# A change to a kernel

A Trainium2 kernel in raw Bass. Each change is traced through the code before it is run; then its result is given, and at the end why.

## The inputs

From the reference program:

~~~python
D_MODEL = 1024
BATCH = 1
SEQ = 512
DEPTH = 2
GRID_W = 64
CTX_LEN = 256
ATTN_HEADS = 4
ATTN_HEAD_DIM = 64
ATTN_V_DIM = 2 * ATTN_HEAD_DIM
ATTN_WIDTH = ATTN_HEADS * ATTN_V_DIM
QK_WIDTH = ATTN_HEADS * 2 * ATTN_HEAD_DIM
POOL_WINDOWS = (2, 4, 8, 16)
POOL_WIDTH = D_MODEL // 4
POOL_GROUP = POOL_WIDTH // len(POOL_WINDOWS)
CONV_WIDTH = D_MODEL // 4
CONV_KERNEL = 31
CONV_PAD = CONV_KERNEL // 2
MIX_WIDTH = ATTN_WIDTH + POOL_WIDTH + CONV_WIDTH
IN_WIDTH = 2 * QK_WIDTH + ATTN_WIDTH + POOL_WIDTH + 2 * CONV_WIDTH
SPLITS = (QK_WIDTH, 2 * QK_WIDTH, 2 * QK_WIDTH + ATTN_WIDTH,
          2 * QK_WIDTH + ATTN_WIDTH + POOL_WIDTH,
          2 * QK_WIDTH + ATTN_WIDTH + POOL_WIDTH + CONV_WIDTH)
FFN_HIDDEN = ((8 * D_MODEL + 3 * 256 - 1) // (3 * 256)) * 256
ROPE_THETA = 10000.0
EPS = 1e-6
BLOCK_Q = 128
DEPTH_2 = 1
V_HEAD_DIM = 128
QK_NOPE_DIM = 128
QK_ROPE_DIM = 64
Q_LORA_RANK = 256
KV_LORA_RANK = 256
MLA_HEADS = D_MODEL // (2 * V_HEAD_DIM)
def setup_inputs(seed=0):
    out = dict(first_inputs(seed))
    for name, value in second_inputs(seed + 1).items():
        if name != "x":
            out[name + "_2"] = value
    return out
def setup_inputs(seed=0):
    import zlib
    import numpy as np
    out = dict(_drawn_inputs(seed))
    spreads = {}
    factors = {'b_mod': 3.061,
     'norm1_g': 8.0,
     'q_norm_g': 8.0,
     'k_norm_g': 8.0,
     'lambda_q1': 6.71,
     'lambda_k1': 8.0,
     'lambda_q2': 27.064,
     'lambda_k2': 2.846,
     'subln_g': 46.277,
     'pool_scale': 8.0,
     'conv_dw_b': 64.0,
     'conv_ln_g': 64.0,
     'conv_ln_b': 64.0,
     'norm2_g': 6.446,
     'ctx_2': 6.376,
     'c_ctx_2': 2.701,
     'b_mod_2': 2.929,
     'g_norm_mix_2': 4.187,
     'g_norm_ffn_2': 16.298,
     'g_q_norm_2': 24.841,
     'w_uq_2': 3.503,
     'g_kv_norm_2': 24.499,
     'lb_fwd_2': 8.0,
     'lb_bwd_2': 8.0,
     'g_hgrn_norm_2': 44.445}
    for name, (base, spread) in spreads.items():
        noise = np.random.default_rng([zlib.crc32(name.encode()), seed]).standard_normal(out[name].shape)
        drawn = base * np.exp(spread * noise) if base else spread * noise
        out[name] = __import__('jax').numpy.asarray(drawn.astype(out[name].dtype))
    for name, factor in factors.items():
        out[name] = (out[name] * factor).astype(out[name].dtype)
    return out
~~~

## The kernel

This version passes the check below. Parts that the changes do not touch are left out, as marked.

~~~python
import math
from contextlib import ExitStack
import numpy as np
import concourse.bass as bass
from concourse import mybir
F32 = mybir.dt.float32
F32R = mybir.dt.float32r
I32 = mybir.dt.int32
ALU = mybir.AluOpType
ACT = mybir.ActivationFunctionType
AXX = mybir.AxisListType.X
P = 128
D = 1024
KD = D // P
# ... lines 15 to 32 left out
CHUNK = 64
# ... lines 34 to 36 left out
A_N1, A_N2, A_SUB, A_PS, A_DWB, A_LNG, A_LNB = 0, 16, 32, 34, 38, 42, 46
A_GM, A_GF, A_GQ, A_GKV, A_LBF, A_LBB, A_GHN, A_GFIN = 50, 58, 66, 68, 70, 78, 86, 87
A_C, A_CC, A_C2, A_CC2, A_ROWS = 95, 103, 111, 119, 127
B_DW, B_QG, B_KG = 0, 124, 126
C_ID, C_ONE, C_BLK, C_SWA, C_SWB, C_MF, C_MB, C_INVI, C_INVE, C_EPS, C_N = (
    0, 128, 256, 384, 512, 640, 768, 896, 898, 930, 932)
def constants():
# ... lines 44 to 53 left out
    for t in range(2):
        for half in range(2):
            w = WINDOWS[2 * t + half]
            rows = slice(64 * half, 64 * half + 64)
            c[rows, C_INVI + t] = np.float32(1.0 / w)
            left = [min(w, j + w - w // 2) for j in range(WPAD)]
            right = [min(w, WPAD - j + w // 2) for j in range(WPAD)]
            c[rows, C_INVE + 16 * t:C_INVE + 16 * t + 16] = (w / np.array(left + right)).astype(np.float32)
# ... lines 62 to 78 left out
def program(nc, a, out, layers=3):
# ... lines 80 to 102 left out
    mods_first = [(0, j) for j in range(8)]
# ... lines 104 to 114 left out
    mod_order = mods_first + [m for n, m in straight if n < base_ffn[0]]
# ... lines 116 to 118 left out
    mod_at = {m: i for i, m in enumerate(mod_order)}
    def mod_both(m):
        return m[0] == 0 or m[1] < 8
    mod_block = {m: n for n, m in straight}
    mod_ops = [0]
    for m in mod_order:
        mod_ops.append(mod_ops[-1] + (0 if m in mods_first else 2 * KD if mod_both(m) else KD))
    FFN_MODS = {0: 8, GROUPS[0]: 8 + GROUPS[0], HID // P - GROUPS[3]: MODN - GROUPS[3]}
    w_mod = [a["w_mod"][0], a["w_mod"][1], a["w_mod_2"][0]]
    b_mod = [a["b_mod"][0], a["b_mod"][1], a["b_mod_2"][0]]
# ... lines 129 to 150 left out
    with ctx:
        def sb(name, shape, dt=F32, scope=ctx):
            return scope.enter_context(nc.sbuf_tensor(name, shape, dt))
        def sem(name):
            return ctx.enter_context(nc.semaphore(name))
# ... lines 156 to 160 left out
        cond = sb("cond", [P, 2, KD, 2])
# ... lines 162 to 167 left out
        mod_bias = sb("mod_bias", [P, 2, 256])
# ... lines 169 to 177 left out
        mod_w = sb("mod_w", [P, 2, 2048])
# ... lines 179 to 197 left out
        with ExitStack() as s:
            l_square = sb("l_square", [P, 2, TOK], F32, s)
            l_root = sb("l_root", [P, 2, TOK], F32, s)
            l_tmp = sb("l_tmp", [P, TOK], F32, s)
        with ExitStack() as s:
            qk_sq = sb("qk_sq", [P, 2, TOK], F32, s)
            qk_g = sb("qk_g", [P, 2, LAT], F32, s)
            qk_cos = sb("qk_cos", [P, 2, LAT], F32, s)
            qk_wide = sb("qk_wide", [P, 2, TOK // P, 2, DH], F32, s)
            qk_sin = sb("qk_sin", [P, LAT], F32, s)
        with ExitStack() as s:
            y_out = sb("y_out", [P, LAT // P, D], F32, s)
        h_lo = sb("h_lo", [P, KD, TOK], F32R)
        with ExitStack() as s:
            vec_a = sb("vec_a", [P, P], F32, s)
# ... lines 213 to 218 stand in the diff
            xg = sb("xg", [P, 2, TOK], F32, s)
            hid_hi = sb("hid_hi", [P, GROUPS[0], TOK], F32R, s)
            hid_lo = sb("hid_lo", [P, GROUPS[0], TOK], F32R, s)
        with ExitStack() as s:
            qk = sb("qk", [P, 8, TOK], F32, s)
            v_nat = sb("v_nat", [P, TOK // P, 512], F32, s)
            u_pool = sb("u_pool", [P, 2, POOL_W], F32, s)
            u_conv = sb("u_conv", [P, 2, CONV_W], F32, s)
            with ExitStack() as s2:
                conv_acc = sb("conv_acc", [P, 2, CONV_W - 2 * PAD], F32, s2)
        with ExitStack() as s:
            cq = sb("cq", [P, 2, LAT], F32, s)
            ckv = sb("ckv", [P, 2, TOK], F32, s)
            kpe = sb("kpe", [P, TOK], F32, s)
            hq = sb("hq", [P, HEADS, LAT], F32, s)
# ... lines 234 to 236 left out
        mod_flat = mod_w[:, :, :].rearrange("p s n -> p (s n)")
# ... lines 238 to 240 left out
        ctx2_in = mod_w[:, 0, :].rearrange("p (t d) -> p t d", d=D)
        w_ukv = mod_w[:, 0, :].rearrange("p (k n) -> p k n", k=2)
        o_mla = mod_w[:, 1, :].rearrange("p (h t) -> p h t", h=HEADS)
        w_uq = f_back[:, 0:1536].rearrange("p (k n) -> p k n", k=2)
        mix_out = f_back[:, 1536:2560].rearrange("p (s t) -> p s t", s=2)
        v_l = v_h
        mix_sq = [cq[:, 0, :], cq[:, 1, :], ckv[:, 0, 0:LAT], ckv[:, 1, 0:LAT]]
        def g_part(at, size):
            return g_buf[:, at:at + size]
        g_sum, g_tail, g_l, g_n = (g_part(TOK * k, TOK) for k in range(4))
        g_q1, g_q2, g_k = (g_part(4 * TOK + LAT * k, LAT) for k in range(3))
        g_state = g_part(4 * TOK + 3 * LAT, 1024)
        g_decay, g_ref, g_last = (g_part(4 * TOK + 3 * LAT + 1024 + 16 * k, NCH) for k in range(3))
        g_mask = rot[:, 0, :]
        ffn_sg = xg
        ffn_h = sq
        ps = ctx.enter_context(nc.psum_tensor("ps", [P, 4096], F32))
        ident = const[:, C_ID:C_ID + P]
        ones = const[:, C_ONE:C_ONE + P]
        eps = const[:, C_EPS:C_EPS + 1]
        const_in, vec_in, x_in_done, rot_in = sem("const_in"), sem("vec_in"), sem("x_in_done"), sem("rot_in")
# ... lines 262 to 267 stand in the diff
        w_landed = [sem("w_landed0"), sem("w_landed1")]
        hi_ready, lo_ready, gemm_done = sem("hi_ready"), sem("lo_ready"), sem("gemm_done")
        psum_free = [sem("psum_free0"), sem("psum_free1")]
        n_sq, n_ss, n_std, n_xg, n_hi, n_h = (sem("n_sq"), sem("n_ss"), sem("n_std"), sem("n_xg"), sem("n_hi"),
                                              sem("n_h"))
        n_added, n_spread, n_turned = sem("n_added"), sem("n_spread"), sem("n_turned")
        conv_sg = sem("conv_sg")
        p_ctx = sem("p_ctx")
        p_sq, p_gain, p_ss, p_std, p_inv, p_spread, p_turned, p_swap, p_cos, p_sin, p_rot, p_done = (
            sem("p_sq"), sem("p_gain"), sem("p_ss"), sem("p_std"), sem("p_inv"), sem("p_spread"), sem("p_turned"),
            sem("p_swap"), sem("p_cos"), sem("p_sin"), sem("p_rot"), sem("p_done"))
        at_s, at_max, at_exp, at_a = sem("at_s"), sem("at_max"), sem("at_exp"), sem("at_a")
        at_t, at_copied, at_pv, at_saved = sem("at_t"), sem("at_copied"), sem("at_pv"), sem("at_saved")
        pad_ready, pool_ready = sem("pad_ready"), sem("pool_ready")
        m_sq, m_ss, m_std, m_o, m_hi, m_lo = (sem("m_sq"), sem("m_ss"), sem("m_std"), sem("m_o"), sem("m_hi"),
                                              sem("m_lo"))
# ... lines 284 to 313 left out
        def mod_part(ring, part, both):
            if part and both:
                return mod_ctx[:, ring, :]
            return mod_w[:, ring, 1024 * part:1024 * part + 256]
        MOD_AT = 1792
        def mod_save(copy, n):
            ms = mods_with.get(n, [])
            if ms:
                l, j = ms[0]
                at = 2048 * (n % 2) + MOD_AT
                copy(modc[:, l % 2, 2 * j:2 * (j + len(ms)), :],
                     ps[:, at:at + 4 * len(ms)].rearrange("p (e c) -> p e c", c=2)).then_inc(mod_saved, len(ms))
        def f_base(l, g0):
            return l * (HID // P) + g0
        ED = 2 * HEADS
        XT_STEPS = 12
        q_scale = 1.0 / math.sqrt(192)
# ... lines 331 to 362 stand in the diff
                        sp.wait_ge(gemm_done, base_in[before[0]])
                cols = slice(256 * j, 256 * j + 256)
                sp.dma_start(mod_w[:, i % 2, :].rearrange("p (k n) -> p k n", n=256),
                             w_mod[l][:, cols].rearrange("(k p) n -> p k n", p=P)).then_inc(mod_landed[i % 2], 16)
                sp.dma_start(mod_bias[0:1, i % 2, :], b_mod[l][cols].rearrange("(o n) -> o n", o=1)
                             ).then_inc(mod_landed[i % 2], 16)
            def load_in(l, b):
                n = base_in[l] + b
                s = n % 2
                if n >= 2:
                    sp.wait_ge(lo_ready, n - 1)
                w = in_width(l, b)
                to = raw[:, s, 0:KD * w].rearrange("p (k n) -> p k n", n=w)
                pieces = in_pieces(l, b)
                at = 0
                for first, width in pieces:
                    src = w_in[l][:, first:first + width].rearrange("(k p) n -> p k n", p=P)
                    if len(pieces) == 2:
                        sp.dma_start(to[:, :, at:at + width], src).then_inc(w_landed[s], 16)
                    else:
                        sp.dma_start(to[:, 0:4, :], src[:, 0:4, :]).then_inc(w_landed[s], 16)
                        sp.dma_start(to[:, 4:8, :], src[:, 4:8, :]).then_inc(w_landed[s], 16)
                    at += width
            def load_cols(n, s, weights, cols, k):
                sp.wait_ge(lo_ready, n - 1)
                to = raw[:, s, 0:k * 256].rearrange("p (k n) -> p k n", n=256)
# ... lines 389 to 401 stand in the diff
                    if b < n_in[l] and (l > 0 or b >= 2):
                        load_in(l, b)
                    for m in mods_with.get(base_in[l] + b - 1, []):
                        load_mod(m)
                if l < 2:
                    if l == 0:
                        sp.wait_ge(pad_ready, 1)
                    else:
                        sp.wait_ge(pw_ps, 2 * l)
                    for g in range(4):
                        half = 64 * (g % 2)
                        sp.dma_start(pool_wt[half:half + 64, g // 2, half:half + 64], a["pool_w"][l][g]).then_inc(pw_in, 16)
                for b in range(2):
                    load_cols(base_out[l] + b, b, w_out[l], slice(256 * b, 256 * b + 256), KD)
                if l == 1 and layers == 3:
                    sp.wait_ge(gemm_done, base_in[1] + 10)
                    sp.dma_start(ctx2_in, a["ctx_2"][0].rearrange("(t p) d -> p t d", p=P)).then_inc(ctx2_landed, 16)
                for m in mods_with.get(base_out[l], []):
                    load_mod(m)
# ... lines 421 to 431 left out
                for b in range(1, 4):
                    for m in mods_with.get(base_out[l] + b, []):
                        load_mod(m)
                if l == 1 and layers == 3:
                    sp.wait_ge(xt_done, XT_STEPS + 4)
                for b_up, b_down, g0, g in ffn_blocks(l):
                    with sp.Fori(0, g // 2) as i:
                        for s in range(2):
# ... lines 440 to 442 left out
                            for half, weights in ((0, w_gate[l]), (128, w_up[l])):
                                sp.dma_start(to[:, :, half:half + 128],
                                             weights[:, cols].rearrange("(k p) n -> p k n", p=P)
                                             ).then_inc(w_landed[s], 16)
                        if ffn_mods(l, g0):
                            j = FFN_MODS[g0]
                            sp.wait_ge(gemm_done, i * 2 + b_up)
                            for s in range(2):
                                cols = bass.ds(i * 512 + 256 * (j + s), 256)
                                sp.dma_start(mod_w[:, s, :].rearrange("p (k n) -> p k n", n=256),
                                             w_mod[l + 1][:, cols].rearrange("(k p) n -> p k n", p=P)
                                             ).then_inc(mod_landed[s], 16)
                                sp.dma_start(mod_bias[0:1, s, :], b_mod[l + 1][cols].rearrange("(o n) -> o n", o=1)
                                             ).then_inc(mod_landed[s], 16)
# ... lines 457 to 468 left out
        def token_columns(pe, at, square, tiles, first, last):
            for j in range(tiles):
                ins = pe.matmul(ps[:, at + j:at + j + 1], square[:, P * j:P * j + P], ones[:, 0:1],
# ... lines 472 to 493 left out
        def attention_pe(pe, l, scores, values):
            us, nc_ = units[l], comps[l]
            def score(u, c):
# ... lines 497 to 502 left out
                for k0, kw in pieces:
                    for j, (q, keys) in enumerate(terms):
# ... lines 505 to 586 left out
        def attention_dve(dve, l, link, background):
# ... lines 588 to 601 left out
            for u, v in enumerate(us):
# ... lines 603 to 617 left out
        def conv_tap(engine, l, t, k, done):
# ... lines 619 to 621 left out
            if k == 0:
                b = col_a[:, A_DWB + 2 * l + t:A_DWB + 2 * l + t + 1]
# ... lines 624 to 655 left out
        def last_layer_pe(pe, products, products_nat, block_ready):
# ... lines 657 to 666 left out
            for h in range(HEADS):
                for d in range(2):
# ... lines 669 to 675 left out
                    half = CHUNK // 2
                    early, late = (0, half) if d == 0 else (half, 0)
                    for c in range(NCH_LAT):
                        row = CHUNK * (c % 2)
                        for q0, k0, kw in ((late, 0, CHUNK), (early, early, half)):
                            q = CHUNK * c + q0
                            ins = pe.matmul(ps[row + k0:row + k0 + kw, 3072 + q:3072 + q + half],
                                            g_k[:, CHUNK * c + k0:CHUNK * c + k0 + kw], g_q2[:, q:q + half],
# ... lines 684 to 686 left out
                    for c in ORDER[d][:-1]:
                        rows = slice(CHUNK * (c % 2), CHUNK * (c % 2) + CHUNK)
                        ins = pe.matmul(ps[:, state_at(c):state_at(c) + P], g_n[rows, P * (c // 2):P * (c // 2) + P],
                                        v_h[rows, c // 2, P * h:P * h + P], start=True, stop=True)
# ... lines 691 to 706 left out
            for i, width in enumerate((LAT, TOK)):
# ... lines 708 to 714 left out
            for i, width in enumerate((LAT, TOK)):
# ... lines 716 to 754 left out
            def scores(u, c):
                half = slice(64 * (u["h"] % 2), 64 * (u["h"] % 2) + 64)
                return [(q_nope[:, u["h"], u["q"]:u["q"] + P], lambda k0, kw: k_nope[:, u["h"], k0:k0 + kw]),
                        (q_rope[half, u["h"] // 2, u["q"]:u["q"] + P], lambda k0, kw: kpe[half, k0:k0 + kw])]
# ... lines 759 to 767 left out
        def last_layer_act(act, next_hi, split_hi):
# ... lines 769 to 813 left out
            for i, (src, width, count) in enumerate(((cq, LAT, 256), (ckv, TOK, 256))):
# ... lines 815 to 850 left out
        def last_layer_dve(dve, link):
            for d, r in enumerate((A_LBF, A_LBB)):
# ... lines 853 to 876 left out
            for h in range(HEADS):
                for d in range(2):
# ... lines 879 to 908 left out
                    for j, c in enumerate(ORDER[d][:-1]):
# ... lines 910 to 919 left out
            for i, (src, width, gain) in enumerate(((cq, LAT, A_GQ), (ckv, TOK, A_GKV))):
# ... lines 921 to 924 left out
            for i, (src, width, gain) in enumerate(((cq, LAT, A_GQ), (ckv, TOK, A_GKV))):
# ... lines 926 to 950 left out
            for h in range(HEADS):
                dve.wait_ge(m_turned, 8 + h + 1)
                dve.scalar_tensor_tensor(hq[:, h, :], hq[:, h, :], col_a[:, A_GHN:A_GHN + 1], ps[:, 512 * h:512 * h + LAT],
# ... lines 954 to 964 left out
        def _(pool):
            def split_lo(n, s, floats):
                pool.wait_ge(hi_ready, n + 1)
                pool.tensor_tensor(w_lo[:, s, 0:floats], raw[:, s, 0:floats], w_hi[:, s, 0:floats].bitcast(F32),
                                   ALU.subtract).then_inc(lo_ready, 1)
            steps = [0]
            def link(ins):
                steps[0] += 1
                ins.then_inc(pool_step, 1)
                pool.wait_ge(pool_step, steps[0])
            pool.memset(mod_bias[:, :, :], 0.0).then_inc(bias_clear, 1)
            pool.memset(pool_wt[:, :, :], 0.0).then_inc(pad_ready, 1)
            for l in range(layers):
                for b in range(2):
                    split_lo(base_in[l] + b, b, block_floats(base_in[l] + b))
# ... lines 980 to 985 stand in the diff
                    pool.memset(u_conv[:, :, :], 0.0).then_inc(pad_ready, 1)
                if l == 2:
                    pool.wait_ge(p_rot, 16)
                    link(pool.memset(g_mask, 1.0))
                    pool.memset(g_mask.rearrange("p (c t) -> p c t", t=CHUNK)[:, :, 0:1], 0.0).then_inc(mask_ready, 1)
                    pool.wait_ge(mod_saved, len(mod_at))
                    for d in range(2):
                        pool.memset(g_masked[:, d, :], 0.0).then_inc(mask_ready, 1)
                for b in range(2, n_in[l]):
                    split_lo(base_in[l] + b, b % 2, block_floats(base_in[l] + b))
                for b in range(2):
                    split_lo(base_out[l] + b, b, KD * 256)
                if l < 2:
                    pool.wait_ge(rot_in, 16)
                    for i in range(8):
# ... lines 1001 to 1016 left out
                    for first, length in ((POOL_LAT, LAT), (POOL_CTX, CTX))[:len(parts[l])]:
                        for buf, rows in ((win_s, slice(0, 64)), (win_t, slice(64, 128))):
                            for side, at in ((0, first), (8, first + length - WPAD)):
                                edge = buf[rows, :, at:at + WPAD]
                                fac = const[rows, C_INVE:C_INVE + 32].rearrange("p (t e) -> p t e", t=2)
# ... lines 1022 to 1037 left out
        def _(act):
# ... lines 1039 to 1064 left out
            def last_blocks(ni, n0):
                for b in range(4):
                    next_hi(n0 + b)
                    if b >= 1:
                        squares_of_block(ni, n0, b - 1)
                squares_of_block(ni, n0, 3)
            def norm(ni):
                T = norm_tokens(ni)
                act.wait_ge(n_ss, ni + 1)
                act.activation(n_root[:, 0:T // P], ps[:, 0:T // P], ACT.Sqrt, bias=eps, scale=1.0 / D).then_inc(n_std, 1)
                if ni == 6:
                    return
                l, which = ni // 2, ni % 2
                for m in range(KD):
                    act.wait_ge(n_xg, KD * ni + m + 1)
                    for c, (t0, tw) in enumerate(spans(T)):
# ... lines 1081 to 1086 stand in the diff
                    act.activation(cond[:, k, :, c], col_a[:, r:r + KD], ACT.Silu).then_inc(cond_ready, 1)
            act.wait_ge(lam_sum, 1)
            act.activation(lam_exp[:, :], ps[:, 3072:3076], ACT.Exp).then_inc(lam_e, 1)
            for l in range(layers):
                T = tok_all[l]
                if l == 0:
                    act.wait_ge(x_ready, XT_STEPS)
                    for m in range(KD):
                        norm_square(0, m)
                    for n in range(2):
                        split_hi(n, n, block_floats(n))
                norm(2 * l)
                if l == 2:
                    last_layer_act(act, next_hi, split_hi)
                else:
                    for b in range(10):
# ... lines 1103 to 1115 left out
                    def qk_square(i):
# ... lines 1117 to 1125 left out
                        gain = col_b[:, (B_QG if i < 4 else B_KG) + l:(B_QG if i < 4 else B_KG) + l + 1]
# ... lines 1127 to 1155 left out
                    for t in range(2):
                        act.wait_ge(pw_ps, 2 * l + t + 1)
                        act.activation(h_hi[:, 4 + t, 0:T], ps[:, 1024 * (t + 1):1024 * (t + 1) + T], ACT.Copy,
                                       scale=col_a[:, A_PS + 2 * l + t:A_PS + 2 * l + t + 1]).then_inc(m_hi, 1)
# ... lines 1160 to 1181 left out
                    for t in range(2):
                        act.wait_ge(c_yn, 2 * l + t + 1)
                        k = 2 * l + t
                        for t0, tw in parts[l]:
                            at = t0 + (PAD if t0 else 0)
                            ins = act.activation(mix_f[:, t, t0:t0 + tw], conv_acc[:, t, at:at + tw], ACT.Silu,
                                                 bias=col_a[:, A_LNB + k:A_LNB + k + 1],
                                                 scale=col_a[:, A_LNG + k:A_LNG + k + 1])
# ... lines 1190 to 1221 left out
        def _(dve):
# ... lines 1223 to 1227 left out
            def mod_step(m, before):
                if m:
                    dve.wait_ge(mod_sum, mod_at[m] + 1)
# ... lines 1231 to 1241 left out
            def norm_add(ni, m):
                T = norm_tokens(ni)
                dve.wait_ge(n_sq, KD * ni + m + 1)
                if m >= 2:
                    dve.wait_ge(n_added, (KD - 1) * ni + m - 1)
                dve.tensor_tensor(n_acc[:, 0:T], n_acc[:, 0:T], sq[:, m % 2, 0:T], ALU.add).then_inc(n_added, 1)
            def add_block(ni, b):
                for m in (2 * b, 2 * b + 1):
                    if m:
                        norm_add(ni, m)
            def norm(ni, gain, mods_needed):
# ... lines 1253 to 1267 left out
                def low(m):
                    dve.wait_ge(n_hi, KD * ni + m + 1)
                    for c, (t0, tw) in enumerate(spans(T)):
# ... lines 1271 to 1274 left out
                for m in range(KD):
# ... lines 1276 to 1281 left out
                    for c, (t0, tw) in enumerate(spans(T)):
# ... lines 1283 to 1291 left out
            def mod_multiply(layer, both, ring, landed, base):
                dve.wait_ge(mod_landed[ring], landed)
                for step in range(2 * KD if both else KD):
                    part = 1 - step % 2 if both else step % 2
                    tile = step // 2 if both else KD // 2 * part + step // 2
                    c = part if both else 0
                    w, to = mod_w[:, ring, 256 * tile:256 * tile + 256], mod_part(ring, part, both)
                    by = cond[:, layer // 2, tile, c:c + 1]
                    if step >= 2:
                        dve.wait_ge(mod_mul, base + (step - 1))
                    elif step == 1 and both:
                        dve.wait_ge(mod_mul, base + 1)
                    if step >= 2:
                        ins = dve.scalar_tensor_tensor(to, w, by, to, ALU.mult, ALU.add)
                    elif both or step == 0:
                        ins = dve.scalar_tensor_tensor(to, w, by, mod_bias[:, ring, :], ALU.mult, ALU.add)
                    else:
                        ins = dve.tensor_scalar(to, w, by, None, ALU.mult)
                    ins.then_inc(mod_mul, 1)
# ... lines 1311 to 1317 stand in the diff
                    for c, (t0, tw) in enumerate(sp_):
                        xt = x[:, bass.ds(pair * 4 + (2 * s + t), 1), t0:t0 + tw].squeeze(1)
                        gate = modc_flat[:, bass.ds(pair * 8 + (96 * (l % 2) + 2 * (chunk + 2 * s + t) + c), 1)]
                        at = 2048 * s + 1024 * t + t0
                        ins = dve.scalar_tensor_tensor(xt, ps[:, at:at + tw], gate, xt, ALU.mult, ALU.add)
                ins.then_inc(psum_free[s], 1)
            dve.wait_ge(vec_t, 1)
            dve.tensor_copy(col_a[:, :], ps[:, 2048:2048 + A_ROWS]).then_inc(cols_ready, 1)
            dve.wait_ge(vec_t, 2)
            dve.tensor_copy(col_b[:, :], ps[:, 2560:2560 + P]).then_inc(cols_ready, 1)
            dve.wait_ge(vec_t, 3)
            dve.tensor_copy(col_c[:, :], ps[0:64, 3072:3080]).then_inc(cols_ready, 1)
            dve.wait_ge(cols_ready, 3)
            for k in range(2):
                dve.tensor_tensor(lam_prod[:, 2 * k:2 * k + 2], col_c[:, 4 * k:4 * k + 2], col_c[:, 4 * k + 2:4 * k + 4],
                                  ALU.mult).then_inc(lam_mul, 1)
            for l in range(2):
                dve.tensor_scalar(gsub[:, l:l + 1], col_a[:, A_SUB + l:A_SUB + l + 1], 1.0 - LAMBDA_INIT[l], None, ALU.mult)
            for s in range(XT_STEPS):
                tt, half = s // 2, s % 2
                dve.wait_ge(xt_done, s + 1)
                dve.tensor_copy(x[:, 4 * half:4 * half + 4, tt * P:(tt + 1) * P],
                                ps[:, 512 * (s % 4):512 * (s % 4) + 512].rearrange("p (k t) -> p k t", t=P)
                                ).then_inc(x_ready, 1)
            dve.wait_ge(lam_e, 1)
# ... lines 1343 to 1355 stand in the diff
                else:
                    for b in range(10):
                        n = base_in[l] + b
                        bank = 2048 * (n % 2)
                        mods_multiply(n)
                        if b < 4:
                            continue
                        dve.wait_ge(gemm_done, n + 1)
                        if b >= 8:
                            dve.wait_ge(conv_sg, 2 * l + b - 7)
                        mod_save(dve.tensor_copy, n)
                        if b < 6:
                            ins = dve.tensor_copy(v_nat[:, :, 256 * (b - 4):256 * (b - 3)],
                                                  ps[:, bank:bank + 1536].rearrange("p (t n) -> p t n", n=256))
                        elif b < 8:
                            dve.wait_ge(pad_ready, 2 * l + 2)
# ... lines 1372 to 1406 left out
                    def window_means():
                        dve.wait_ge(pool_ready, l + 1)
                        for t in range(2):
                            for win, rows in ((win_s, slice(0, 64)), (win_t, slice(64, 128))):
                                for t0, tw in parts[l]:
                                    at = POOL_CTX if t0 else POOL_LAT
                                    u = u_pool[rows, t, at:at + tw]
                                    ins = dve.scalar_tensor_tensor(u, win[rows, t, at:at + tw],
                                                                   const[rows, C_INVI + t:C_INVI + t + 1], u,
# ... lines 1416 to 1421 left out
                    if l == 1 and layers == 3:
                        for s in range(4):
                            tt, half = s // 2, s % 2
                            dve.wait_ge(xt_done, XT_STEPS + s + 1)
                            dve.tensor_copy(x[:, 4 * half:4 * half + 4, LAT + tt * P:LAT + (tt + 1) * P],
# ... lines 1427 to 1440 left out
                    for t in range(2):
                        dve.wait_ge(m_hi, 8 * l + 1 + t)
                        dve.scalar_tensor_tensor(h_lo[:, 4 + t, 0:T], ps[:, 1024 * (t + 1):1024 * (t + 1) + T],
                                                 col_a[:, A_PS + 2 * l + t:A_PS + 2 * l + t + 1],
# ... lines 1445 to 1471 left out
                        dve.tensor_tensor(h_lo[:, 6 + t, 0:T], mix_f[:, t, 0:T], h_hi[:, 6 + t, 0:T].bitcast(F32),
                                          ALU.subtract).then_inc(m_lo, 1)
                for b in range(4):
                    if b >= 1:
                        mods_multiply(base_out[l] + b)
                    dve.wait_ge(gemm_done, base_out[l] + b + 1)
                    mod_save(dve.tensor_copy, base_out[l] + b)
                    add_to_x(b // 2, base_out[l] + b % 2, b % 2, l, 16, parts[l])
                    if b >= 1:
                        add_block(2 * l + 1, b - 1)
                add_block(2 * l + 1, 3)
                norm(2 * l + 1, (A_N2, A_N2 + 8, A_GF)[l], (24, 48, 72)[l])
                for b_up, b_down, g0, g in ffn_blocks(l):
                    with dve.Fori(0, g // 2) as i:
                        for s in range(2):
                            f = i * 2 + (f_base(l, g0) + s)
# ... lines 1488 to 1494 stand in the diff
                                dve.tensor_copy(modc_lat[:, bass.ds(i * 4 + (48 * ((l + 1) % 2) + 2 * (j + s)), 2), :],
                                                ps[:, 2048 * s + MOD_AT:2048 * s + MOD_AT + 2].unsqueeze(2)
                                                ).then_inc(mod_saved, 1)
                            dve.tensor_tensor(ffn_h[:, s, 0:T], ffn_sg[:, s, 0:T], ps[:, 2048 * s + 1024:2048 * s + 1024 + T],
                                              ALU.mult).then_inc(psum_free[s], 1)
                            dve.wait_ge(f_hi, f + 1)
                            tile = bass.ds(i * 2 + s, 1)
                            dve.tensor_tensor(hid_lo[:, tile, 0:T], ffn_h[:, s:s + 1, 0:T],
                                              hid_hi[:, tile, 0:T].bitcast(F32), ALU.subtract).then_inc(f_lo, 1)
                    if g0 + g < HID // P:
                        with dve.Fori(0, 2) as i:
                            for s in range(2):
                                add_to_x(i, b_down + s, s, l, 40, parts[l])
                        continue
                    for b in range(4):
# ... lines 1510 to 1512 left out
                    add_block(2 * l + 2, 3)
            if layers == 3:
                norm(6, A_GFIN, 0)
        @block.tensor
        def _(pe):
            def mod_step(m, before):
                if before:
                    pe.wait_ge(mod_copied, mod_at[before] + 1)
                    for e in range(2):
                        ins = pe.matmul(ps[:, 3840 + 2 * e:3842 + 2 * e], mod_row[:, mod_at[before] % 2, P * e:P * e + P],
                                        ident[0:2, 0:2], start=True, stop=True)
                    if not m:
                        ins.then_inc(mod_cols, 1)
                if m:
                    l, j = m
# ... lines 1528 to 1538 stand in the diff
                    mod_step(m, before)
            def norm(ni, next_block):
                pe.wait_ge(psum_free[0], next_block // 2) if next_block else None
                T = norm_tokens(ni)
                pe.wait_ge(n_added, (KD - 1) * (ni + 1))
                token_columns(pe, 0, n_acc, T // P, True, True).then_inc(n_ss, 1)
                pe.wait_ge(psum_free[1], next_block // 2) if next_block else None
                pe.wait_ge(n_spread, ni + 1)
                for j in range(T // P):
                    ins = pe.transpose(ps[:, RSTD_AT + P * j:RSTD_AT + P * j + P], n_wide[:, j, :], ident)
                ins.then_inc(n_turned, 1)
            def mod_part_sum(s, k, ring, both):
                at = 2048 * s + MOD_AT + 4 * k
                for e in range(2):
                    for part in range(2):
                        to = at + 2 * e + part if both else at + e
                        ins = pe.matmul(ps[:, to:to + 1], mod_part(ring, part, both)[:, P * e:P * e + P], ones[:, 0:1],
                                        start=(both or part == 0), stop=(both or part == 1))
                return ins
            def mods_sum(n):
# ... lines 1559 to 1561 left out
                def run():
                    for k, m in enumerate(ms):
                        pe.wait_ge(mod_mul, mod_ops[mod_at[m] + 1])
                        ins = mod_part_sum(n % 2, k, mod_at[m] % 2, mod_both(m))
# ... lines 1566 to 1569 left out
            def products(s, k_tiles, width, sp_, hi, lo, k_ready=None, then=None, order=None):
                wh, wl = views(s, k_tiles, width)
                for t in range((width + P - 1) // P):
                    cols = slice(t * P, min(width, t * P + P))
                    m = cols.stop - cols.start
                    for at_k, k in enumerate(order or range(k_tiles)):
                        if t == 0 and k_ready:
                            k_ready(at_k)
                        for j, (w, v) in enumerate(((wh, hi), (wh, lo), (wl, hi))):
# ... lines 1579 to 1585 left out
            def products_nat(s, width, tiles, then=None):
                wh, wl = views(s, KD, width)
                for t in range(tiles):
                    rows = slice(t * P, t * P + P)
                    for k in range(KD):
                        for j, (w, v) in enumerate(((wh, h_hi), (wh, h_lo), (wl, h_hi))):
                            ins = pe.matmul(ps[:, 2048 * s + width * t:2048 * s + width * (t + 1)], v[:, k, rows],
# ... lines 1593 to 1601 left out
            pe.wait_ge(vec_in, 16 * vec_dmas)
            pe.transpose(ps[:, 2048:2048 + A_ROWS], vec_a[0:A_ROWS, :], ident[0:A_ROWS, 0:A_ROWS]).then_inc(vec_t, 1)
            pe.transpose(ps[:, 2560:2560 + P], vec_b[:, :], ident).then_inc(vec_t, 1)
            pe.transpose(ps[0:64, 3072:3080], vec_c[:, :], ident[0:8, 0:8]).then_inc(vec_t, 1)
            pe.wait_ge(x_in_done, 32)
            for s in range(XT_STEPS):
                tt, half = s // 2, s % 2
                if s >= 4:
                    pe.wait_ge(x_ready, s - 3)
                for k in range(4):
                    f = (4 * half + k) * P
# ... lines 1613 to 1615 left out
            pe.matmul(ps[:, 3072:3076], ones[0:64, :], lam_prod[:, :], start=True, stop=True).then_inc(lam_sum, 1)
            pe.wait_ge(cond_ready, 4)
            mod_list(mods_first)
            for l in range(layers):
# ... lines 1620 to 1623 left out
                else:
# ... lines 1625 to 1690 left out
                    for t in range(2):
                        ins = over(ones, lambda t0, tw: conv_acc[:, t, t0 + (PAD if t0 else 0):t0 + (PAD if t0 else 0) + tw],
# ... lines 1693 to 1723 left out
                for b_up, b_down, g0, g in ffn_blocks(l):
                    def mods_at(i, s):
                        def run():
                            m = mod_at[l + 1, FFN_MODS[g0]]
                            pe.wait_ge(mod_mul, i * (2 * KD) + (mod_ops[m] + (s + 1) * KD))
# ... lines 1729 to 1756 left out
_INS = ["x", "c", "ctx", "c_ctx", "w_mod", "b_mod", "norm1_g", "w_in", "q_norm_g", "k_norm_g", "lambda_q1", "lambda_k1",
        "lambda_q2", "lambda_k2", "subln_g", "pool_w", "pool_scale", "conv_dw_w", "conv_dw_b", "conv_ln_g", "conv_ln_b",
        "w_out", "norm2_g", "w_ffn_in", "w_ffn_out", "c_2", "ctx_2", "c_ctx_2", "w_mod_2", "b_mod_2", "g_norm_mix_2",
        "g_norm_ffn_2", "w_in_2", "g_q_norm_2", "w_uq_2", "g_kv_norm_2", "w_ukv_2", "lb_fwd_2", "lb_bwd_2",
        "g_hgrn_norm_2", "w_out_2", "w_gate_2", "w_up_2", "w_down_2", "g_final_2"]
# ... lines 1762 to 1776 left out
~~~

## The check

Each version is built for the chip and then run in the instruction-level simulator with its race detector on. The run must end, and the outputs must be finite and agree with the reference within bounds. A version can fail by a data race, a semaphore race, a deadlock, NaN or inf, wrong values, a read of memory that it has not written, or a refusal by the build. The simulator fills memory that was never written with NaN and refuses most reads of bytes that still belong to an earlier tile.

## Change 1, to the kernel above

~~~diff
--- before.py
+++ after.py
@@ -213,6 +213,9 @@
             vec_b = sb("vec_b", [P, P], F32, s)
             vec_c = sb("vec_c", [8, 64], F32, s)
             x_in = sb("x_in", [P, TOK // P, D], F32, s)
+            mod_w0 = sb("mod_w0", [P, 2, 2048], F32, s)
+            mod_bias0 = sb("mod_bias0", [1, 2048], F32, s)
+        first_w = [mod_w[:, 0, :], mod_w[:, 1, :], mod_w0[:, 0, :], mod_w0[:, 1, :]]
         with ExitStack() as s:
             sq = sb("sq", [P, 2, TOK], F32, s)
             n_wide = sb("n_wide", [P, TOK // P, P], F32, s)
@@ -262,6 +265,8 @@
         vec_t, cols_ready, cond_ready = sem("vec_t"), sem("cols_ready"), sem("cond_ready")
         lam_mul, lam_sum, lam_e = sem("lam_mul"), sem("lam_sum"), sem("lam_e")
         xt_done, x_ready = sem("xt_done"), sem("x_ready")
+        first_landed = [sem(f"first_landed{k}") for k in range(4)]
+        first_bias = sem("first_bias")
         mod_landed = [sem("mod_landed0"), sem("mod_landed1")]
         mod_sum, mod_copied, mod_cols = sem("mod_sum"), sem("mod_copied"), sem("mod_cols")
         mod_saved, mod_mul, bias_clear = sem("mod_saved"), sem("mod_mul"), sem("bias_clear")
@@ -331,32 +336,21 @@
         @block.sync
         def _(sp):
             sp.dma_start(const[:, :], a["const"]).then_inc(const_in, 16)
-            rows = [("norm1_g", A_N1, 16), ("norm2_g", A_N2, 16), ("subln_g", A_SUB, 2), ("pool_scale", A_PS, 4),
-                    ("conv_dw_b", A_DWB, 4), ("conv_ln_g", A_LNG, 4), ("conv_ln_b", A_LNB, 4),
-                    ("g_norm_mix_2", A_GM, 8), ("g_norm_ffn_2", A_GF, 8), ("g_q_norm_2", A_GQ, 2),
-                    ("g_kv_norm_2", A_GKV, 2), ("lb_fwd_2", A_LBF, 8), ("lb_bwd_2", A_LBB, 8),
-                    ("g_hgrn_norm_2", A_GHN, 1)]
-            for name, r, k in rows:
-                sp.dma_start(vec_a[r:r + k, :], a[name].rearrange("l (m p) -> (l m) p", p=P)).then_inc(vec_in, 16)
-            for name, r in (("g_final_2", A_GFIN), ("c_ctx", A_CC), ("c_ctx_2", A_CC2)):
-                sp.dma_start(vec_a[r:r + 8, :], a[name].rearrange("(m p) -> m p", p=P)).then_inc(vec_in, 16)
-            for name, r in (("c", A_C), ("c_2", A_C2)):
-                sp.dma_start(vec_a[r:r + 8, :], a[name].rearrange("b (m p) -> (b m) p", p=P)).then_inc(vec_in, 16)
-            sp.dma_start(vec_b[0:124, :], a["conv_dw_w"].rearrange("l k (t p) -> (l k t) p", p=P)).then_inc(vec_in, 16)
-            for name, r in (("q_norm_g", B_QG), ("k_norm_g", B_KG)):
-                for half in range(2):
-                    sp.dma_start(vec_b[r:r + 2, 64 * half:64 * half + 64], a[name]).then_inc(vec_in, 16)
-            for i, name in enumerate(("lambda_q1", "lambda_k1", "lambda_q2", "lambda_k2")):
-                sp.dma_start(vec_c[2 * i:2 * i + 2, :], a[name]).then_inc(vec_in, 16)
             sp.dma_start(x_in[:, 0:4, :], a["x"][0].rearrange("(t p) d -> p t d", p=P)).then_inc(x_in_done, 16)
             sp.dma_start(x_in[:, 4:6, :], a["ctx"][0].rearrange("(t p) d -> p t d", p=P)).then_inc(x_in_done, 16)
+            def load_first_mod(i):
+                if i >= 4:
+                    sp.wait_ge(mod_sum, i - 3)
+                sp.dma_start(first_w[i % 4].rearrange("p (k n) -> p k n", n=256),
+                             w_mod[0][:, 256 * i:256 * i + 256].rearrange("(k p) n -> p k n", p=P)
+                             ).then_inc(first_landed[i % 4], 16)
             def load_mod(m):
                 l, j = m
                 i = mod_at[m]
                 if i >= 2:
                     before = mod_order[i - 2]
                     if before in mods_first:
-                        sp.wait_ge(mod_sum, i - 1)
+                        sp.wait_ge(mod_sum, len(mods_first))
                     elif before in mod_block:
                         sp.wait_ge(gemm_done, mod_block[before] + 1)
                     else:
@@ -389,13 +383,14 @@
                 src = weights[:, cols].rearrange("(k p) n -> p k n", p=P)
                 sp.dma_start(to[:, 0:k // 2, :], src[:, 0:k // 2, :]).then_inc(w_landed[s], 16)
                 sp.dma_start(to[:, k // 2:k, :], src[:, k // 2:k, :]).then_inc(w_landed[s], 16)
-            sp.wait_ge(bias_clear, 1)
-            for m in mods_first[:2]:
-                load_mod(m)
+            sp.dma_start(mod_bias0[0:1, :], b_mod[0][0:2048].rearrange("(o n) -> o n", o=1)).then_inc(first_bias, 16)
+            for i in range(4):
+                load_first_mod(i)
             for b in range(2):
                 load_in(0, b)
-            for m in mods_first[2:]:
-                load_mod(m)
+            for i in range(4, len(mods_first)):
+                load_first_mod(i)
+            sp.wait_ge(bias_clear, 1)
             sp.dma_start(rot[:, :, :], a["rot_a"]).then_inc(rot_in, 16)
             for l in range(layers):
                 for b in range(n_in[l] + 1):
@@ -980,6 +975,7 @@
                 if l < 2:
                     if l == 0:
                         pool.wait_ge(xt_done, XT_STEPS)
+                        pool.wait_ge(mod_sum, len(mods_first))
                     else:
                         pool.wait_ge(gemm_done, base_in[l])
                     pool.memset(u_pool[:, :, :], 0.0).then_inc(pad_ready, 1)
@@ -1081,6 +1077,23 @@
                         ins = act.activation(h_hi[:, m, t0:t0 + tw], xg[:, m % 2, t0:t0 + tw], ACT.Identity,
                                              bias=modc[:, l % 2, 24 * which + m, c:c + 1])
                     ins.then_inc(n_hi, 1)
+            rows = [("norm1_g", A_N1, 16), ("norm2_g", A_N2, 16), ("subln_g", A_SUB, 2), ("pool_scale", A_PS, 4),
+                    ("conv_dw_b", A_DWB, 4), ("conv_ln_g", A_LNG, 4), ("conv_ln_b", A_LNB, 4),
+                    ("g_norm_mix_2", A_GM, 8), ("g_norm_ffn_2", A_GF, 8), ("g_q_norm_2", A_GQ, 2),
+                    ("g_kv_norm_2", A_GKV, 2), ("lb_fwd_2", A_LBF, 8), ("lb_bwd_2", A_LBB, 8),
+                    ("g_hgrn_norm_2", A_GHN, 1)]
+            for name, r, k in rows:
+                act.dma_start(vec_a[r:r + k, :], a[name].rearrange("l (m p) -> (l m) p", p=P)).then_inc(vec_in, 16)
+            for name, r in (("g_final_2", A_GFIN), ("c_ctx", A_CC), ("c_ctx_2", A_CC2)):
+                act.dma_start(vec_a[r:r + 8, :], a[name].rearrange("(m p) -> m p", p=P)).then_inc(vec_in, 16)
+            for name, r in (("c", A_C), ("c_2", A_C2)):
+                act.dma_start(vec_a[r:r + 8, :], a[name].rearrange("b (m p) -> (b m) p", p=P)).then_inc(vec_in, 16)
+            act.dma_start(vec_b[0:124, :], a["conv_dw_w"].rearrange("l k (t p) -> (l k t) p", p=P)).then_inc(vec_in, 16)
+            for name, r in (("q_norm_g", B_QG), ("k_norm_g", B_KG)):
+                for half in range(2):
+                    act.dma_start(vec_b[r:r + 2, 64 * half:64 * half + 64], a[name]).then_inc(vec_in, 16)
+            for i, name in enumerate(("lambda_q1", "lambda_k1", "lambda_q2", "lambda_k2")):
+                act.dma_start(vec_c[2 * i:2 * i + 2, :], a[name]).then_inc(vec_in, 16)
             act.wait_ge(cols_ready, 3)
             for k, (lat, cx) in enumerate(((A_C, A_CC), (A_C2, A_CC2))):
                 for c, r in enumerate((lat, cx)):
@@ -1311,7 +1324,7 @@
             def mods_multiply(n):
                 for m in mods_with.get(n, []):
                     i = mod_at[m]
-                    mod_multiply(m[0], mod_both(m), i % 2, 32 * (i // 2 + 1), mod_ops[i])
+                    mod_multiply(m[0], mod_both(m), i % 2, 32 * ((i - len(mods_first)) // 2 + 1), mod_ops[i])
             def add_to_x(pair, n0, s, l, chunk, sp_):
                 dve.wait_ge(gemm_done, pair * 2 + (n0 + 1))
                 for t in range(2):
@@ -1343,13 +1356,12 @@
             for l in range(2):
                 link(dve.scalar_tensor_tensor(lam[:, l:l + 1], lam_exp[:, l:l + 1], LAMBDA_INIT[l],
                                               lam_exp[:, 2 + l:3 + l], ALU.add, ALU.subtract))
+            for m in range(1, KD):
+                norm_add(0, m)
             mod_list(mods_first)
             dve.wait_ge(cond_ready, 4)
             for l in range(layers):
                 T = tok_all[l]
-                if l == 0:
-                    for m in range(1, KD):
-                        norm_add(0, m)
                 norm(2 * l, (A_N1, A_N1 + 8, A_GM)[l], (8, 48, 72)[l])
                 if l == 2:
                     last_layer_dve(dve, link)
@@ -1488,7 +1500,7 @@
                             if ffn_mods(l, g0):
                                 j = FFN_MODS[g0]
                                 m = mod_at[l + 1, j]
-                                mod_multiply(l + 1, False, s, i * 32 + 32 * (m // 2 + 1),
+                                mod_multiply(l + 1, False, s, i * 32 + 32 * ((m - len(mods_first)) // 2 + 1),
                                              i * (2 * KD) + (mod_ops[m] + s * KD))
                             dve.wait_ge(f_silu, f + 1)
                             if ffn_mods(l, g0):
@@ -1528,11 +1540,12 @@
                     i = mod_at[m]
                     if i and not before:
                         pe.wait_ge(mod_saved, i)
-                    pe.wait_ge(mod_landed[i % 2], 32 * (i // 2 + 1))
+                    pe.wait_ge(first_landed[i % 4], 16 * (i // 4 + 1))
+                    pe.wait_ge(first_bias, 16)
                     for k in range(KD):
-                        pe.matmul(ps[0:2, 3584:3840], cond[:, l // 2, k, :], mod_w[:, i % 2, 256 * k:256 * k + 256],
+                        pe.matmul(ps[0:2, 3584:3840], cond[:, l // 2, k, :], first_w[i % 4][:, 256 * k:256 * k + 256],
                                   start=(k == 0), stop=False)
-                    pe.matmul(ps[0:2, 3584:3840], ones[0:1, 0:2], mod_bias[0:1, i % 2, :], start=False, stop=True
+                    pe.matmul(ps[0:2, 3584:3840], ones[0:1, 0:2], mod_bias0[0:1, 256 * i:256 * i + 256], start=False, stop=True
                               ).then_inc(mod_sum, 1)
             def mod_list(ms):
                 for m, before in zip(ms + [None], [None] + ms):
~~~

### Trace

1. Hunks in order.
 - Scope of `vec_a`: adds `mod_w0` [P,2,2048] and `mod_bias0` [1,2048]; `first_w` is a four-slot list.
 - Semaphores: `first_landed` (four), `first_bias`.
 - SP head: the vector loads leave; `load_first_mod` is added; `load_mod` now waits `mod_sum` at `len(mods_first)`.
 - SP body: one bias load, four weight loads, two `load_in`, four more weight loads, and `bias_clear` moved after them.
 - Pool: an extra wait on `mod_sum` before the clears of `u_pool` and `u_conv`.
 - ACT: takes the vector loads, incrementing `vec_in`.
 - DVE: `mods_multiply` and the FFN multiply rebase their `mod_landed` counts; the `norm_add(0, m)` loop moves before `mod_list`.
 - PE: `mod_step` reads `first_w` and `mod_bias0`.

2. Memory: what shares bytes with `mod_w0`? The scope closes, so later scopes reuse its addresses from the same base.
 - First scope: `vec_a` 0–512, `vec_b` to 1024, `vec_c` to 1280, `x_in` (6·1024·4) to 25856, `mod_w0` to 42240, `mod_bias0` to 50432.
 - Second scope: `sq` 0–6144, `n_wide` to 9216, `xg` to 15360, then `hid_hi` and `hid_lo`.
 - Third scope: `qk` 0–24576, `v_nat` to 36864, then `u_pool` and `u_conv`, each at least 2·768·4 = 6144 bytes, so to at least 49152, then `conv_acc`, at least 6144 more.
 The third scope already reaches past 50432, so the peak does not grow.

3. Which overlaying writers can run before the first modulations finish? `sq` and `xg` stay below 15360, in `vec_*` and `x_in`. ACT writes `sq` only after `act.wait_ge(x_ready, XT_STEPS)`, and the `x_in` transposes precede that; PE issued the vector transposes before them, and PE matmuls complete in order. `hid_hi` is an FFN tile, far behind the first GEMM. `v_nat` is copied after `gemm_done`, which PE can raise only after `mod_list(mods_first)` in its program order. The dangerous pair is `pool.memset(u_pool...)` and `pool.memset(u_conv...)`: these land in 36864 and up, over `mod_w0` slot 1 and `mod_bias0`. Formerly `xt_done` 12 was enough. The added `pool.wait_ge(mod_sum, len(mods_first))` is 8, raised by the last bias matmul of mod 7. PE completes in order, so every read of `first_w` and `mod_bias0` is finished, and the DMA writes were awaited before those reads. Closed.

4. Ring counts of the first loads. i=0..3 write slots 0..3 with no wait. i=4 waits `mod_sum` 1 and rewrites slot 0, whose reader mod 0 has then completed. i=7 waits `mod_sum` 4 and rewrites slot 3, read by mod 3. PE waits `first_landed[i % 4]` at 16·(i//4+1): i=0 wants 16, i=3 wants 16, i=4 wants 32 on semaphore 0, i=7 wants 32 on semaphore 3. Two loads of one slot are never in flight together, because the second follows a `mod_sum` that followed the first's full count. No early increment can fill a wait. `first_bias` gets one DMA and one threshold, 16. Sound.

5. Indices. `mods_first` is (0,0)..(0,7), at places 0..7 of `mod_order`, so columns 256·i of `w_mod[0]` match j. `b_mod[0][0:2048]` covers 8·256. The bias matmul has K=1, `ones[0:1, 0:2]` and `mod_bias0[0:1, ...]` both on partition 0, N=256. The weight operand `first_w[i % 4][:, 256*k:256*k+256]` ends at 2048 for k=7. Legal and fully written by the load.

6. Handoff to the ordinary ring. For i=8, in ring 0, `before` is `mods_first[6]`; for i=9, in ring 1, `mods_first[7]`. Both wait `mod_sum` 8, so slots 0 and 1 of `mod_w`, last read by mods 4 and 5, are free. `load_mod` adds 32 per use (weights and bias). Earlier mods no longer touch `mod_landed`, so i=8 should want 32: 32·((8−8)//2+1) = 32. i=10 wants 64. The FFN formula is shifted by the same 8 and still adds i·32 per trip. Are older increments expected elsewhere? The printed increments of `mod_landed` are only those in `load_mod` and the FFN loop.

7. `mod_bias` clear: Pool memsets it and raises `bias_clear`. Only `load_mod` now writes that buffer, and every such call comes after the moved `sp.wait_ge(bias_clear, 1)`. DVE reads all its partitions after `mod_landed`, hence after the clear too. PE no longer reads it. Order holds.

8. Vector loads on ACT. Count: 14+3+2+1+4+4 = 28, as before, so `16 * vec_dmas` is met as it was. The Trainium skill's DMA page lists ACT as an HWDGE issuer. ACT issues them before its wait on `cols_ready`, and needs nothing from PE to do so. PE waits for the total, so completion order among them does not matter. Rows 0..126 of `vec_a` and all of `vec_b` and `vec_c` are still covered.

9. Can the moved `norm_add` loop close a cycle? DVE now waits `n_sq` from ACT before serving `mod_copied`. ACT needs `cols_ready` 3, `lam_sum`, and `x_ready` 12; DVE supplied the first and last earlier, and PE raises `lam_sum` before its `cond_ready` wait. ACT's squares need `n_added`, which this very loop supplies. None needs a modulation. PE may do mod 0 and then stand at `mod_copied` until DVE arrives. SP loads 4..7 wait only on `mod_sum`; the `load_in` calls with n<2 wait on nothing. The body of `norm_square` is left out, but its squares already ran without any order against DVE's modulation copies. The chain ends.

10. Does the moved loop read stale data? Each add waits `n_sq` m+1, and for m≥2 `n_added` m−1, so the same-engine accumulation in `n_acc` has a semaphore. It touches no PSUM, so bank 7 modulation traffic is unaffected.

11. Pool's longer wait: the `split_lo` of blocks 0 and 1 come first, so PE's first GEMMs have their inputs; `mod_sum` 8 depends on SP, PE and DVE, none of which needs `pad_ready` beyond what Pool already gave. DVE wants the later `pad_ready` only from b=6. This wait terminates.

12. Weighing: no fault remains in the printed lines. The riskiest new access is the DMA and PE use of `mod_w0` and `mod_bias0` under the later `u_pool` and `u_conv` bytes; Pool's wait on `mod_sum` closes it. Remaining doubt lies in omitted lines. The forecast is a pass.

Verdict before the run: it passes the check (chance of passing: 87 in 100).

### Result

The version passed the check.

## Why change 1 passed

A near version failed with a data race:

~~~text
RaceCondition: Single-core race (core 0)
WRITE(u_pool) without proper synchronization with prior op READ(mod_bias0) which is PE instruction #61, but this WRITE is only synchronized with PE instructions through #52.
Prior Instruction I-9334 :  PE Matmult out=[dt.float32@ps_set+3584:[[4096, 2], [1, 256]]] in=[dt.float32@mod_bias0_set:[[2048, 1], [1, 256]], dt.float32@const_set+128:[[932, 1], [1, 2]]] start_tensor_calc=False stop_tensor_calc=True tile_size=(32, 32) tile_position=(0, 0)  update:S[mod_sum]++1
Current Instruction I-1303 :  PL Memset wait:S[xt_done]>=12 out=[dt.float32@u_pool_set:[[1600, 128], [1, 1600]]] mode=Const constant=0  update:S[pad_ready]++1
~~~

From that version to this one:

~~~diff
--- before.py
+++ after.py
@@ -976,4 +976,5 @@
                     if l == 0:
                         pool.wait_ge(xt_done, XT_STEPS)
+                        pool.wait_ge(mod_sum, len(mods_first))
                     else:
                         pool.wait_ge(gemm_done, base_in[l])
~~~

The weakest place is `pool.memset(u_pool[:, :, :], 0.0)`. The first scope holds 25856 bytes per partition before the new tensors, so `mod_w0` takes 25856 to 42240 and `mod_bias0` 42240 to 50432. In the later scope `qk` and `v_nat` end at 36864. The message gives `u_pool` 1600 floats, so it runs to 43264, over the end of `mod_w0` and the first 1024 bytes of `mod_bias0`.

Before the change `mod_step` read `mod_w` and `mod_bias`, neither in that scope, and `x_in` ended at 25856, below `u_pool`, so `xt_done` at 12 was enough. Now it reads `mod_bias0[0:1, 256 * i:256 * i + 256]`. PE does this after the transposes that `xt_done` counts.

The near version lacks only `pool.wait_ge(mod_sum, len(mods_first))`. Its message names that pair: I-1303 waits `xt_done` 12 and is ordered only through PE #52, while I-9334 reads `mod_bias0` as PE #61.

The rule comes from the message: a write needs order with every earlier read of its bytes. `mod_sum` at 8 supplies it. The increment sits on the bias matmul of each of the eight first modulations, the last one to read the new tensors, and a skill page states that matmuls complete in program order.

On a chip. No chip run of this version is shown, and a pass in the simulator leaves that open.

The trace in hindsight. The forecast was right, and step 3 decided it: it found Pool's clears over the new tensors and closed them with the wait whose absence broke the near version.

Step 7 is false in "Only `load_mod` now writes that buffer". Pool's memset writes `mod_bias` as well, and SP's FFN loop loads `mod_bias[0:1, s, :]`; step 6 itself mentions that loop. Its conclusion stands, since those FFN loads also follow the `bias_clear` wait in SP's program.

Step 9 rests on the unprinted body of `norm_square`, and the "only" in step 11's "only from b=6" on unprinted DVE lines, while the wait at b=6 is printed. The pass settles both for the simulator: no deadlock and no race was reported. Step 9 is also wrong that the squares "already ran without any order against DVE's modulation copies". By its own account they need `n_added`, and before the change DVE raised that only after `mod_list(mods_first)`, so the squares that wait on it followed the copies. Step 11 leaves ACT out of what `mod_sum` 8 depends on: `cond_ready` comes from ACT, and so does the `n_sq` that the moved loop awaits. Its conclusion stands, since no printed ACT line waits on `pad_ready` and the run ended. The numbers of steps 2, 4, 6 and 8 recount correctly.

To carry over. When a new scratch tensor joins a scope whose bytes a later scope reuses, lay out both scopes in bytes and check that each later writer waits for the last reader of the new tensor, not only of the old ones.
